# A change to a kernel

A Trainium2 kernel in raw Bass for eight cores. Each change is traced through the code before it is run; then its result is given, and at the end why.

## The inputs

From the reference program:

~~~python
D_MODEL = 1024
BATCH = 8
SEQ = 2048
DEPTH = 1
D_CONV = 1024
CONV_W = 3
N_HEADS = 16
HEAD_DIM = 64
N_KV = 4
GROUP = N_HEADS // N_KV
D_ATT = N_HEADS * HEAD_DIM
D_KV = N_KV * HEAD_DIM
CMP_LEN = 32
CMP_STRIDE = 16
CMP_HID = 128
SLC_LEN = 64
N_SEL = 8
WINDOW = 512
Q_BLOCK = 64
N_MIXERS = 2
NORM_EPS = 1e-6
SPLITS = (D_CONV, D_CONV, D_CONV, D_CONV,
          D_ATT,
          D_KV, D_KV, D_KV, D_KV, D_KV, D_KV,
          3 * N_HEADS,
          D_ATT,
          N_MIXERS * D_MODEL)
N_IN = 4 * D_CONV + 2 * D_ATT + 6 * D_KV + 3 * N_HEADS + N_MIXERS * D_MODEL
def setup_inputs(seed: int = 0) -> dict:
    key = jax.random.key(seed)
    ks = jax.random.split(key, 16)
    nrm = lambda k, shape, scale: jax.random.normal(k, shape, jnp.float32) * scale
    return {
        "x": nrm(ks[0], (BATCH, SEQ, D_MODEL), 1.0),
        "norm_w": 1.0 + nrm(ks[1], (DEPTH, D_MODEL), 0.02),
        "w_in": nrm(ks[2], (DEPTH, D_MODEL, N_IN), D_MODEL ** -0.5),
        "conv_w": nrm(ks[3], (DEPTH, CONV_W, D_CONV), CONV_W ** -0.5),
        "conv_b": nrm(ks[4], (DEPTH, D_CONV), 0.02),
        "cmp_pe_k": nrm(ks[5], (DEPTH, CMP_LEN, HEAD_DIM), 0.1),
        "cmp_pe_v": nrm(ks[6], (DEPTH, CMP_LEN, HEAD_DIM), 0.1),
        "cmp_w1_k": nrm(ks[7], (DEPTH, CMP_LEN * HEAD_DIM, CMP_HID), (CMP_LEN * HEAD_DIM) ** -0.5),
        "cmp_w2_k": nrm(ks[8], (DEPTH, CMP_HID, HEAD_DIM), CMP_HID ** -0.5),
        "cmp_w1_v": nrm(ks[9], (DEPTH, CMP_LEN * HEAD_DIM, CMP_HID), (CMP_LEN * HEAD_DIM) ** -0.5),
        "cmp_w2_v": nrm(ks[10], (DEPTH, CMP_HID, HEAD_DIM), CMP_HID ** -0.5),
        "w_proj_a": nrm(ks[11], (DEPTH, D_CONV, D_MODEL), D_CONV ** -0.5),
        "w_proj_b": nrm(ks[12], (DEPTH, D_ATT, D_MODEL), D_ATT ** -0.5),
        "w_out": nrm(ks[13], (DEPTH, D_MODEL, D_MODEL), D_MODEL ** -0.5),
        "final_norm_w": 1.0 + nrm(ks[14], (D_MODEL,), 0.02),
    }
~~~

## The kernel

This version passes the check below. Parts that the changes do not touch are left out, as marked.

~~~python
from collections import namedtuple
import ml_dtypes
import numpy as np
import concourse.bass as bass
import concourse.mybir as mybir
from concourse.bass_utils import run_bass_kernel_spmd
F32 = mybir.dt.float32
BF16 = mybir.dt.bfloat16
AF = mybir.ActivationFunctionType
ALU = mybir.AluOpType
D = 1024
T = 2048
# ... lines 13 to 19 stand in the diff
O_KC, O_VC, O_KS, O_VS, O_KW, O_VW = 5120, 5376, 5632, 5888, 6144, 6400
O_GN, O_ZB, O_GM = 6656, 6704, 7728
NCMP = 127
# ... lines 23 to 26 left out
def _consts():
    c = {}
    c["ident"] = np.eye(128, dtype=np.float32)
# ... lines 30 to 32 left out
    tt = np.arange(T)
# ... lines 34 to 42 left out
    kc = np.stack([np.concatenate([alc, np.zeros((24, NCMP)), NEG * (blk == 32 * tg - 1 + row)], 0) for tg in range(4)], 1)
# ... lines 44 to 63 left out
    vcc = np.concatenate([np.ones((NCMP, 1), np.float32), ov], 1)
    c["vcc"] = np.tile(vcc[:, None, :], (1, NG, 1))
# ... lines 66 to 68 left out
    F = np.where(forced, 100.0, np.where(j <= cur, 0.0, -100.0)).astype(np.float32)
    c["fimp"] = np.ascontiguousarray(F.reshape(16, 128, 32).transpose(1, 0, 2))
    return {n: np.ascontiguousarray(a).astype(ml_dtypes.bfloat16) for n, a in c.items()}
# ... lines 72 to 87 stand in the diff
        nonlocal n, unit, c, w
        tg = G % 4
        for pos, rs in enumerate(banks):
            pieces, off = [], 0
            for r in rs:
                lo, hi = (0, 3) if kind == "c" else (max(0, r), min(3, r + 4) if kind == "w" else 3)
                pieces.append(Piece(4 * tg + r, r, lo, hi, off))
                off += 128 * (hi - lo + 1)
            segs.setdefault(seg, []).append(
                Step(n, kind, G, G // 4, tg, hl, tuple(pieces), off, pos == 0, pos == len(banks) - 1, unit, c, w))
# ... lines 98 to 103 left out
    for hl in range(4):
        add(-1, "c", 0, hl, [(0,)])
    for G in range(16):
        tg = G % 4
        for hl in range(4):
            add(G, "w", G, hl, [(-1,), (0,), (-4, 1), (-3, 2), (-2, 3)] if tg else [(0,), (1, 3), (2,)])
        for hl in range(4):
            add(G, "s", G, hl, [(r,) for r in range(-4 * tg, 1)] + [(1, 3), (2,)])
            if G < 15:
                for nxt in ((0, 1), (2,), (3,), ())[hl]:
                    add(G, "c", G + 1, nxt, [(0,)])
    return segs
# ... lines 116 to 125 stand in the diff
        conv = []
        for _ in range(CONV_UNITS[G]):
            conv += [(kind, unit // 4, unit % 4) for kind in CONV_KINDS]
            unit += 1
        jobs = [("Q", G + 3, 0), ("Q", G + 3, 1)] if G + 3 < 16 else []
        jobs += conv
        if g + 1 < NG:
# ... lines 133 to 141 left out
        by_seg[G] = jobs
    assert unit == 32
    out, count, quota = [], {}, []
    for seg in sorted(by_seg):
# ... lines 146 to 162 stand in the diff
SEGS = _plan_steps()
# ... lines 164 to 171 stand in the diff
    nc = bass.Bass("TRN2", target_bir_lowering=False)
    dr = {}
    for n, s in list(_IN_SHAPES.items()) + list(_CONST_SHAPES.items()):
        dr[n] = nc.dram_tensor(n, s, BF16 if n in _CONST_SHAPES else F32, kind="ExternalInput").ap()
    out_d = nc.dram_tensor("out", [T, D], F32, kind="ExternalOutput").ap()
    a_d = nc.dram_tensor("scr_a", [8, 128, T], BF16, kind="Internal").ap().rearrange("k p t -> p k t")
# ... lines 178 to 184 stand in the diff
    total = 212000 // 32 * 32
    arena = nc.alloc_sbuf_tensor("s_arena", [128, total // 4], F32)
    base = nc.sbuf_base - total
    place = {"at": 0, "end": total}
    def ar(n, shp, dt):
        size = -(-int(np.prod(shp[1:])) * (4 if dt == F32 else 2) // 32) * 32
        t = nc.alloc_sbuf_tensor_at("s_" + n, shp, dt, offset=base + place["at"])
        place["at"] += size
        assert place["at"] <= place["end"], (n, place["at"], place["end"])
        return t
    hT = ar("hT", [128, 8, T], BF16)
    ident = ar("ident", [128, 128], BF16)
    cwT = ar("cwT", [128, 8, 3], F32)
    cbT = ar("cbT", [128, 8], F32)
    stat = ar("stat", [128, 112], F32)
    at_KS = place["at"]
    KSs = [ar("KS%d" % i, [128, T], BF16) for i in range(2)]
    KWs = [ar("KW%d" % i, [96, T], BF16) for i in range(2)]
    at_Q = place["at"]
    Q = ar("Q", [128, 4, T], BF16)
    at_V = place["at"]
    V2s = [ar("V2%d" % i, [128, 16, 2, 65], BF16) for i in range(2)]
    wa = [ar("wa%d" % i, [128, 8, 256], BF16) for i in range(4)]
    at_wc = place["at"]
    wc = [ar("wc%d" % i, [128, 8, 128], BF16) for i in range(8)]
# ... lines 210 to 214 left out
    KC = ar("KC", [128, 4, NG * NCMP], BF16)
    VC = ar("VC", [NCMP, NG, 97], BF16)
# ... lines 217 to 245 left out
    w1k = ar("w1k", [128, 16, 128], BF16)
    w1v = ar("w1v", [128, 16, 128], BF16)
    w2k = ar("w2k", [128, 64], BF16)
    w2v = ar("w2v", [128, 64], BF16)
    pek = ar("pek", [128, 16, 2], BF16)
    pev = ar("pev", [128, 16, 2], BF16)
    hids = [ar("hid%d" % i, [128, 128], BF16) for i in range(2)]
    wgn = ar("wgn", [128, 8, 48], BF16)
# ... lines 254 to 265 left out
    wt = [wslot("wt%d" % i, off, [128, 8, 256]) for i, off in enumerate(tail_at)]
    wos = [wslot("wo%d" % i, at_Q + 8192 * i, [128, 8, 512]) for i in range(2)]
# ... lines 268 to 281 left out
    sem = nc.alloc_semaphore
    l_id, l_cst, l_kcvc, l_aug, l_cw1, l_gn, l_nw, l_fnw = [sem("ld_" + n) for n in ("ident", "cst", "kcvc", "kaug", "w1", "wgn", "nw", "fnw")]
    l_x = [sem("ld_x%d" % i) for i in range(NX)]
    l_q = [sem("ld_qaug%d" % i) for i in range(4)]
    l_wa = [sem("ld_wa%d" % i) for i in range(4)]
    l_wc = [sem("ld_wc%d" % i) for i in range(8)]
    l_wt = [sem("ld_wt%d" % i) for i in range(16)]
    l_wo = sem("ld_wo")
    l_a = [sem("ld_a%d" % i) for i in range(2)]
    l_b = [sem("ld_b%d" % i) for i in range(2)]
    l_xr = [sem("ld_xr%d" % i) for i in range(3)]
    t_a = [sem("st_a%d" % i) for i in range(3)]
# ... lines 294 to 300 stand in the diff
    s_zt, s_zs, s_nq, s_oT = [sem(n) for n in ("z_tanh", "zsil", "Qsel", "obT")]
    s_has, s_u, s_y0, s_y1, s_y2, s_st, s_sz, s_yb, s_oa = [sem(n) for n in ("has", "u", "y_tap2", "y_tap1", "y_tap0", "sz_tanh", "sz", "y_gate", "out_a")]
    s_pb, s_pbe, s_cm, s_hid, s_c2, s_kcv = [sem(n) for n in ("pebias_mm", "pebias", "cmp_mm", "cmp_hid", "cmp2_mm", "KCVC")]
    s_S, s_exp, s_pv, s_O = [sem(n) for n in ("scores", "exp", "pv", "O_unit")]
    s_oc, s_r1, s_r2, s_ci, s_im = [sem(n) for n in ("O_cmp", "csum", "crecip", "cimp", "impacc")]
    s_impm, s_top, s_sel = [sem(n) for n in ("impm", "top8", "negw")]
    s_cf1, s_cf2, s_cf3 = sem("osum"), sem("orecip"), sem("ocoef")
# ... lines 308 to 321 stand in the diff
            return JOB["kc", 3, 3]
        kind, g = name
        return {"Q": JOB["Q", 4 * g + 3, 1], "KV": JOB["V", g, 3]}.get(kind) or JOB["z", 4 * g + 3, 1]
    def tcols(tg):
        return slice(tg * 512, (tg + 1) * 512)
    def read_out(j):
        return {"kc": (s_kce, 2 * j.i + 2), "Q": (s_q, 2 * j.i + 2), "K": (s_k, 2 * j.i + 2),
                "V": (s_v, j.i + 1), "z": (s_zs, j.i + 1), "n": (s_nq, 4 * j.i + 4), "o": (s_oT, j.i + 1),
                "h": (s_has, j.i + 1), "c": (s_u, j.i + 1), "a": (s_sz, j.i + 1), "b": (s_yb, j.i + 1)}[j.kind]
# ... lines 331 to 337 stand in the diff
        mm.then_inc(s_xT, 1)
    def pe_dense(jobs, ring):
        for pos, j in enumerate(jobs):
            bank = PS[j.slot]
            if pos >= ring:
# ... lines 343 to 349 stand in the diff
                    (slot, _), c0, tg = wa_at[("KC", "VC")[j.a // 2]], 128 * (j.a % 2), j.b
# ... lines 351 to 360 stand in the diff
                        mm.then_inc(s_job, 1)
                    yield
            elif j.kind == "V":
                slot = wa_at["KV", j.a][0]
                for i in range(4):
                    t0 = j.b * 512 + i * 128
                    for k in range(8):
                        mm = tensor.matmul(bank[:, 128 * i:128 * (i + 1)], hT[:, k, t0:t0 + 128], wa[slot][:, k, 128:256],
                                           start=(k == 0), stop=(k == 7))
                        if i == 3 and k == 7:
                            mm.then_inc(s_job, 1)
                        if k % 4 == 3:
# ... lines 373 to 379 stand in the diff
                        mm = tensor.matmul(bank[:, 256 * i:256 * (i + 1)], hT[:, k, t0:t0 + 128], wa[slot][:, k, :],
                                           start=(k == 0), stop=(k == 7))
# ... lines 382 to 385 left out
            elif j.kind == "n":
                tensor.wait_ge(s_sel, j.a + 1)
                for i in range(4):
                    mm = tensor.transpose(psbf(j.slot)[0:32, i * 128:(i + 1) * 128], negws[j.a % 2][:, i, :], ident[:, :])
# ... lines 390 to 401 left out
            else:
                s = 4 * (j.a % 2) + CONV_KINDS.index(j.kind)
                tensor.wait_ge(l_wc[s], 16 * (j.a // 2 + 1))
                for k in range(8):
                    mm = tensor.matmul(bank[:, :], wc[s][:, k, :], hT[:, k, tcols(j.b)], start=(k == 0), stop=(k == 7))
# ... lines 407 to 409 left out
    def pe_front():
        tensor.wait_ge(l_id, 16)
        for tt in range(4):
# ... lines 413 to 426 stand in the diff
            for k in range(8):
# ... lines 428 to 440 stand in the diff
            mm.then_inc(s_pb, 1)
        def second(e):
            tensor.wait_ge(s_hid, e + 1)
            if e >= 2:
                tensor.wait_ge(s_kcv, e - 1)
            if e % 2 == 0:
                tensor.matmul(PS[2][0:64, 0:NCMP], w2k[:, :], hids[0][:, 0:NCMP], start=True, stop=True).then_inc(s_c2, 1)
            else:
                tensor.matmul(PS[3][0:NCMP, 0:64], hids[1][:, 0:NCMP], w2v[:, :], start=True, stop=True).then_inc(s_c2, 1)
        for e in range(8):
            src, w1 = ((kcTs, w1k), (vcTs, w1v))[e % 2]
            for p in range(16):
                mm = tensor.matmul(PS[e % 2][:, 0:NCMP], w1[:, p, :], src[e // 2][:, (p % 8) // 2, p // 8:p // 8 + NCMP, p % 2],
                                   start=(p == 0), stop=(p == 15))
# ... lines 455 to 462 stand in the diff
            m = 32 * s.tg + 31
            mm = tensor.matmul(bank[0:m, :], KC[:, s.tg, s.g * NCMP:s.g * NCMP + m], Q[:, s.hl, q0:q0 + 512], start=True, stop=True)
        else:
            if s.kind == "s" and s.first:
                tensor.wait_ge(s_nq, 4 * s.G + s.hl + 1)
            K, rows = (KSs[s.g % 2], 128) if s.kind == "s" else (KWs[s.g % 2], 96)
# ... lines 469 to 479 left out
    def pe_pv(s):
# ... lines 481 to 488 left out
        if s.kind == "c":
            m = 32 * s.tg + 31
            for i in range(4):
                mm = tensor.matmul(acc[:, i * 97:(i + 1) * 97], P[0:m, i * 128:(i + 1) * 128], VC[0:m, s.g, :], start=True, stop=True)
        else:
            vb = 0 if s.kind == "s" else 1
            for p in s.pieces:
                for i in range(p.lo, p.hi + 1):
                    at = p.off + 128 * (i - p.lo)
# ... lines 498 to 504 stand in the diff
        tensor.wait_ge(l_aug, 16 * 4)
        tensor.wait_ge(s_zero, 4)
# ... lines 507 to 522 stand in the diff
        pe_pv(STEPS[-2])
        pe_pv(STEPS[-1])
    def pe_out(tt, banks):
        tensor.wait_ge(s_mix, 8 * (tt // 4 + 1))
        if tt == 0:
            tensor.wait_ge(l_wo, 16 * 2)
        if 1 <= tt <= 12:
            tensor.wait_ge(s_xadd, 2 * tt)
        for hf in range(2):
# ... lines 532 to 535 left out
    def pe_tail():
        tensor.wait_ge(s_exp, N_STEPS)
        tensor.wait_ge(s_O, 128)
        for j in DENSE[-2:]:
            tensor.wait_ge(*read_out(j))
        it = 0
        for tg in range(4):
            for c in range(8):
                for q, (blk, evac) in enumerate(((0, s_sg0), (2, s_m), (1, s_sg1), (3, s_mb))):
                    m = 4 * it + q
                    if m >= 6:
                        tensor.wait_ge((s_sg0, s_m, s_sg1, s_mb)[(m - 6) % 4], (m - 6) // 4 + 1)
                    if tg == 0 and c % 2 == 0:
                        tensor.wait_ge(l_wt[4 * (c // 2) + blk], 16)
                    if c == 0 and q == 1:
                        tensor.wait_ge(l_a[tg % 2], 16 * (tg // 2 + 1))
                    if c == 0 and q == 3:
                        tensor.wait_ge(l_b[tg % 2], 16 * (tg // 2 + 1))
                    for k in range(8):
                        src = (hT[:, k, tcols(tg)], tas[tg % 2][:, k, :], hT[:, k, tcols(tg)], tbs[tg % 2][:, k, :])[q]
                        mm = tensor.matmul(PS[m % 6][:, :], wt[4 * (c // 2) + blk][:, k, (c % 2) * 128:(c % 2 + 1) * 128], src,
                                           start=(k == 0), stop=(k == 7))
                    mm.then_inc(s_pt, 1)
                it += 1
                if tg == 0 and c == 3:
                    tensor.wait_ge(s_oT, 15)
                    for i in range(4):
                        tensor.wait_ge(s_ob, 60 + i + 1)
                        for cc in range(2):
                            mm = tensor.transpose(psbf(6)[:, cc * 512 + i * 128:cc * 512 + (i + 1) * 128],
                                                  obts[i][:, cc * 128:(cc + 1) * 128], ident[:, :])
                    mm.then_inc(s_job, 1)
                    tensor.wait_ge(s_oT, 16)
                if tg and c % 2 == 1:
                    pe_out(4 * (tg - 1) + c // 2, (6, 7))
        tensor.wait_ge(s_mix, 32)
        for i, banks in enumerate(((6, 7), (0, 1), (2, 3), (4, 5))):
            pe_out(12 + i, banks)
    def act_square(tt):
        scalar.wait_ge(l_x[tt % NX], 16 * (tt // NX + 1))
        scalar.activation(junk[:, :], xts[tt % NX][:, :], AF.Square, scale=1.0 / 32, accum_out=stat[:, tt:tt + 1]).then_inc(s_ms, 1)
        scalar.wait_ge(s_ms, tt + 1)
# ... lines 578 to 586 stand in the diff
        scalar.wait_ge(s_job, j.k + 1)
        if j.kind == "kc":
            dst = (kcTs, vcTs)[j.a // 2][2 * (j.a % 2) + 1]
            for e in range(2):
                scalar.copy(dst[64 * e:64 * e + 64, :, 32 * j.b:32 * j.b + 32, :].rearrange("d a c b -> d c a b"),
                            PS[j.slot][64:128, :].rearrange("d (c a b e) -> d c a b e", a=4, b=2, e=2)[:, :, :, :, e]).then_inc(s_kco, 1)
        elif j.kind == "Q":
            for h in range(2):
                scalar.activation(Q[0:64, 2 * j.b + h, tcols(j.a % 4)], PS[j.slot][64 * h:64 * h + 64, :], AF.Copy, scale=0.125).then_inc(s_q, 1)
        elif j.kind == "z":
            if j.i >= 2:
                scalar.wait_ge(s_zs, j.i - 1)
            scalar.activation(zth[j.i % 2][:, :], PS[j.slot][:, :], AF.Tanh, scale=0.5).then_inc(s_zt, 1)
        elif j.kind == "h":
            if j.i >= 2:
                scalar.wait_ge(s_u, j.i - 1)
            scalar.copy(has[j.i % 2][:, :], PS[j.slot][:, :]).then_inc(s_has, 1)
        elif j.kind == "a":
            if j.i >= 2:
# ... lines 606 to 628 stand in the diff
        scalar.wait_ge(s_pbe, 2)
        for e in range(8):
            scalar.wait_ge(s_cm, e + 1)
# ... lines 632 to 638 stand in the diff
            scalar.wait_ge(s_S, s.n + 1)
            P, bank = Pbs[s.n % 4], PS[s.n % 3]
# ... lines 641 to 645 left out
            while pos < len(DENSE) and DENSE[pos].n < s.n:
                act_job(DENSE[pos])
# ... lines 648 to 650 left out
    def act_tail():
        scalar.wait_ge(s_oa, 32)
        scalar.wait_ge(s_zs, 32)
        def mean_square(tt):
            scalar.wait_ge(s_xadd, 2 * tt + 2)
            scalar.activation(junk2[:, :], xr[tt % 3][:, :], AF.Square, scale=1.0 / 32, accum_out=stat[:, 50 + tt:51 + tt]).then_inc(s_fs, 1)
            scalar.wait_ge(s_fs, tt + 1)
            scalar.activation(stat[:, 70 + tt:71 + tt], stat[:, 50 + tt:51 + tt], AF.Sqrt, bias=EPS).then_inc(s_fq, 1)
        it = 0
        for tg in range(4):
# ... lines 661 to 671 left out
        for tt in range(11, 16):
            mean_square(tt)
    def dve_xn(tt):
        vector.wait_ge(s_rt, tt + 1)
        vector.reciprocal(stat[:, 32 + tt:33 + tt], stat[:, 16 + tt:17 + tt]).then_inc(s_rs, 1)
        vector.wait_ge(s_rs, tt + 1)
        if tt >= 4:
            vector.wait_ge(s_xT, tt - 3)
        vector.scalar_tensor_tensor(out=xns[tt % 4][:, :], in0=xts[tt % NX][:, :], scalar=stat[:, 32 + tt:33 + tt],
                                    in1=nwb[:, :], op0=ALU.mult, op1=ALU.mult).then_inc(s_xn, 1)
    def dve_job(j):
# ... lines 683 to 700 left out
        if j.kind == "kc":
            dst = (kcTs, vcTs)[j.a // 2][2 * (j.a % 2)]
            for e in range(2):
                vector.tensor_copy(dst[64 * e:64 * e + 64, :, 32 * j.b:32 * j.b + 32, :].rearrange("d a c b -> d c a b"),
                                   PS[j.slot][0:64, :].rearrange("d (c a b e) -> d c a b e", a=4, b=2, e=2)[:, :, :, :, e]).then_inc(s_kce, 1)
        elif j.kind == "K":
            vector.tensor_copy(KSs[j.a % 2][0:64, tcols(j.b)], PS[j.slot][0:64, :]).then_inc(s_k, 1)
            vector.tensor_copy(KWs[j.a % 2][0:64, tcols(j.b)], PS[j.slot][64:128, :]).then_inc(s_k, 1)
        elif j.kind == "V":
            vector.tensor_copy(V2s[j.a % 2][:, 4 * j.b:4 * j.b + 4, :, 0:64],
                               PS[j.slot][:, :].rearrange("p (i b d) -> p i b d", i=4, b=2)).then_inc(s_v, 1)
        elif j.kind == "n":
            for hl in range(4):
                vector.tensor_copy(Q[96:128, hl, tcols(j.a % 4)], psbf(j.slot)[0:32, 0:512]).then_inc(s_nq, 1)
        elif j.kind == "o":
            dve_obt(j.a, j.slot)
        elif j.kind == "c":
            o, ct, p = 2 + j.b * 512, j.a, j.i % 2
            vector.wait_ge(s_has, j.i + 1)
            vector.tensor_tensor(u[:, o:o + 512], PS[j.slot][:, :], has[p][:, :], op=ALU.mult).then_inc(s_u, 1)
# ... lines 721 to 723 left out
            vector.tensor_scalar(y[p][:, :], u[:, o:o + 512], cwT[:, ct, 2:3], cbT[:, ct:ct + 1], op0=ALU.mult, op1=ALU.add).then_inc(s_y0, 1)
# ... lines 725 to 730 left out
        elif j.kind == "b":
            p = j.i % 2
            vector.wait_ge(s_y2, j.i + 1)
            vector.tensor_tensor(y[p][:, :], PS[j.slot][:, :], y[p][:, :], op=ALU.mult).then_inc(s_yb, 1)
# ... lines 735 to 738 left out
            vector.tensor_tensor(oas[j.i % 3][:, :], y[p][:, :], sz[p][:, :], op=ALU.mult).then_inc(s_oa, 1)
    def dve_obt(G, slot):
# ... lines 741 to 759 stand in the diff
            vector.wait_ge(s_c2, 2 * g + 1)
            vector.tensor_copy(KC[0:64, :, g * NCMP:(g + 1) * NCMP],
                               PS[2][0:64, 0:NCMP].unsqueeze(1).to_broadcast([64, 4, NCMP])).then_inc(s_kcv, 1)
            vector.wait_ge(s_c2, 2 * g + 2)
            vector.tensor_copy(VC[:, g, 0:64], PS[3][0:NCMP, 0:64]).then_inc(s_kcv, 1)
    def dve_cmp(s):
# ... lines 766 to 769 left out
        vector.tensor_copy(O_sts[s.G % 2][:, 0, :, s.hl, :], acc[:, :, 0:65]).then_inc(s_oc, 1)
# ... lines 771 to 777 left out
        if s.hl:
            vector.wait_ge(s_ci, c + 1)
            if s.hl > 1:
                vector.wait_ge(s_im, 3 * s.G + s.hl - 1)
# ... lines 782 to 810 left out
    def dve_attention():
# ... lines 812 to 819 left out
        pos = 0
# ... lines 821 to 831 left out
    def dve_residual(tt):
# ... lines 833 to 835 left out
        for hf in range(2):
            cols = slice(hf * 512, (hf + 1) * 512)
            vector.tensor_tensor(xr[tt % 3][:, cols], PS[banks[hf]][:, :], xr[tt % 3][:, cols], op=ALU.add).then_inc(s_xadd, 1)
    def dve_final(tt):
        vector.wait_ge(s_fq, tt + 1)
        vector.reciprocal(stat[:, 90 + tt:91 + tt], stat[:, 70 + tt:71 + tt]).then_inc(s_fr, 1)
# ... lines 842 to 847 left out
    def dve_tail():
        vector.wait_ge(l_fnw, 16)
        it = 0
        for tg in range(4):
            for c in range(8):
# ... lines 853 to 867 left out
                if tg == 0 and c == 3:
                    vector.wait_ge(s_job, len(JOBS) + 1)
# ... lines 870 to 873 left out
        for tt in range(11, 16):
            dve_final(tt - 1)
# ... lines 876 to 925 stand in the diff
        gpsimd.wait_ge(s_cf3, G + 1)
        for i in range(4):
# ... lines 928 to 941 left out
            if G:
                gpsimd.wait_ge(s_job, JOB["o", G - 1, 0].k + 1)
# ... lines 944 to 958 stand in the diff
            if G == 0:
                load_conv(1)
            for ct in range(2, 8):
                if JOB["b", ct - 2, 3].seg + 1 == G:
                    load_conv(ct)
# ... lines 964 to 967 left out
            if G == 13:
                gpsimd.wait_ge(s_job, JOB["Q", 15, 1].k + 1)
# ... lines 970 to 976 left out
        load_tail(14)
        pool_combine(15)
# ... lines 979 to 985 stand in the diff
            sync.wait_ge(s_S, SEG_END[G - 4])
        sync.dma_start(out=Q[96:128, :, tcols(s)], in_=dr["stair"][:, tcols(s)].unsqueeze(1).to_broadcast([32, 4, 512])).then_inc(l_q[s], 16)
        sync.dma_start(out=Q[64:72, :, tcols(s)], in_=dr["qal"][:, 4 * (G // 4):4 * (G // 4) + 4, tcols(s)]).then_inc(l_q[s], 16)
    def sp_front():
        def load_x(tt):
            if tt >= NX:
                sync.wait_ge(s_xn, tt - NX + 1)
            sync.dma_start(out=xts[tt % NX][:, :], in_=xv[tt]).then_inc(l_x[tt % NX], 16)
        sync.dma_start(out=ident[:, :], in_=dr["ident"]).then_inc(l_id, 16)
        load_x(0)
        sync.dma_start(out=nwb[:, :], in_=dr["nw_b"]).then_inc(l_nw, 16)
        for tt in range(1, 5):
            load_x(tt)
        sync.dma_start(out=tri[:, :, :], in_=dr["tri"]).then_inc(l_cst, 16)
        sync.dma_start(out=fimp[:, :, :], in_=dr["fimp"]).then_inc(l_cst, 16)
        sync.dma_start(out=cwT[:, :, :], in_=dr["conv_wT"]).then_inc(l_cst, 16)
        sync.dma_start(out=cbT[:, :], in_=dr["conv_bT"]).then_inc(l_cst, 16)
        for tt in range(5, 16):
# ... lines 1004 to 1014 stand in the diff
            if G + 3 < 16:
                sp_qaug(G + 3)
            for j in DENSE:
                if j.seg == G and j.kind == "b":
                    sync.wait_ge(s_oa, j.i + 1)
                    sync.dma_start(out=a_d[:, j.a, tcols(j.b)], in_=oas[j.i % 3][:, :]).then_inc(t_a[j.i % 3], 16)
                elif j.seg == G and j.kind == "o":
# ... lines 1022 to 1036 left out
    def sp_tail():
# ... lines 1038 to 1049 left out
        sync.dma_start(out=fnw[:, :], in_=dr["fnw_b"]).then_inc(l_fnw, 16)
# ... lines 1051 to 1059 left out
        for tt in range(16):
            if tt == 4:
                sp_load_a(3)
                sp_load_b(3)
            store(tt)
            if tt + 3 < 16:
# ... lines 1066 to 1072 stand in the diff
    sp_front(), sp_attention(), sp_tail()
    return nc
_NC_CACHE = {}
# ... lines 1076 to 1091 stand in the diff
    return shared
def kernel(**inputs):
    key = "main"
# ... lines 1095 to 1097 left out
    shared = _host_inputs(inputs)
    x = np.asarray(inputs["x"], dtype=np.float32)
# ... lines 1100 to 1106 left out
~~~

## The check

Each version is built for the chip and then run in the instruction-level simulator with its race detector on. The run must end, and the outputs must be finite and agree with the reference within bounds. A version can fail by a data race, a semaphore race, a deadlock, NaN or inf, wrong values, a read of memory that it has not written, or a refusal by the build. The simulator fills memory that was never written with NaN and refuses most reads of bytes that still belong to an earlier tile.

## Change 1, to the kernel above

~~~diff
--- before.py
+++ after.py
@@ -13,7 +13,6 @@
 NH = 16
 NG = 4
 HD = 64
-N_IN = 9776
 NEG = -30000.0
 EPS = 1e-6
 O_HA, O_B, O_C, O_ZA, O_Q = 0, 1024, 2048, 3072, 4096
@@ -72,16 +71,19 @@
 _CONST_SHAPES = {"ident": [128, 128], "tri": [128, 2, 128], "kaug_s": [64, T], "kaug_w": [32, T],
                  "kaug_c": [64, 4, NG * NCMP], "stair": [32, T], "qal": [8, NH, T], "vcc": [NCMP, NG, 33],
                  "fimp": [128, 16, 32]}
-_IN_SHAPES = {"x": [T, D], "w_in": [D, N_IN], "nw_b": [128, D], "conv_wT": [128, 8, 3], "conv_bT": [128, 8],
-              "peT_k": [64, 64], "peT_v": [64, 64], "w1k": [2048, 128], "w1v": [2048, 128],
-              "w2k": [128, 64], "w2v": [128, 64], "wpa": [D, D], "wpb": [D, D], "wo": [D, D], "fnw_b": [128, D]}
+_IN_SHAPES = {"x": [T, D], "nw_b": [128, D], "conv_wT": [128, 8, 3], "conv_bT": [128, 8],
+              "w_att": [14, 128, 8, 256], "w_conv": [8, 4, 128, 8, 128], "w_tail": [4, 4, 128, 8, 256], "w_gn": [128, 8, 48],
+              "wo": [2, 128, 8, 512], "pe_k": [128, 16, 2], "pe_v": [128, 16, 2], "w1k": [128, 16, 128], "w1v": [128, 16, 128],
+              "w2k": [128, 64], "w2v": [128, 64], "fnw_b": [128, D]}
 NX = 10
 Step = namedtuple("Step", "n kind G g tg hl pieces width first last unit c w")
 Piece = namedtuple("Piece", "kt r lo hi off")
 Job = namedtuple("Job", "k seg kind a b i n slot")
 CONV_UNITS = [0, 2, 2, 3, 0, 2, 2, 3, 0, 2, 2, 3, 1, 3, 3, 4]
-O_CONV = {"h": O_HA, "c": O_C, "a": O_ZA, "b": O_B}
 CONV_KINDS = "hcab"
+WA_BLOCKS = ["KC", "VC", ("Q", 0), ("KV", 0), ("Z", 0)]
+for _g in range(1, NG):
+    WA_BLOCKS += [("KV", _g), ("Q", _g), ("Z", _g)]
 def _plan_steps():
     segs, n, unit, c, w = {}, 0, 0, 0, 0
     def add(seg, kind, G, hl, banks):
@@ -116,10 +118,10 @@
 def _parts(kind):
     return 4 if kind == "n" else 8
 def _plan_jobs(segs):
-    by_seg = {-1: []}
-    by_seg[-1] += [("kc", p, tg) for tg in range(4) for p in range(4)]
-    by_seg[-1] += [("Q", tg, h) for tg in range(3) for h in range(2)]
-    by_seg[-1] += [(kind, 0, tg) for tg in range(4) for kind in "KV"]
+    by_seg = {-2: [], -1: [(kind, 0, tg) for tg in range(4) for kind in "KV"]}
+    for tg in range(4):
+        by_seg[-2] += [("kc", p, tg) for p in range(4)]
+        by_seg[-2] += [("Q", tg, h) for h in range(2)] if tg < 3 else []
     unit = 0
     for G in range(16):
         g, tg = G // 4, G % 4
@@ -146,17 +148,14 @@
         steps = segs.get(seg, [])
         total = sum(_parts(kind) for kind, _, _ in by_seg[seg])
         given = [(total * (i + 1)) // len(steps) for i in range(len(steps))]
-        if seg >= 0:
-            quota += [g1 - g0 for g0, g1 in zip([0] + given, given)]
-        else:
-            quota += [0] * len(steps)
+        quota += [g1 - g0 for g0, g1 in zip([0] + given, given)]
         done = 0
         for pos, (kind, a, b) in enumerate(by_seg[seg]):
             done += _parts(kind)
-            at = -1 if seg < 0 else steps[[x >= done for x in given].index(True)].n
-            n_front = len(by_seg[-1])
+            at = -1 if seg == -2 else steps[[x >= done for x in given].index(True)].n
+            n_front = len(by_seg[-2])
             k = len(out)
-            slot = 2 + k % 4 if seg < 0 else 6 + (k - n_front) % 2
+            slot = 2 + k % 4 if seg == -2 else 6 + (k - n_front) % 2
             out.append(Job(k, seg, kind, a, b, count.get(kind, 0), at, slot))
             count[kind] = count.get(kind, 0) + 1
     return out, quota
@@ -164,8 +163,8 @@
 STEPS = [s for seg in sorted(SEGS) for s in SEGS[seg]]
 N_STEPS = len(STEPS)
 JOBS, QUOTA = _plan_jobs(SEGS)
-FRONT = [j for j in JOBS if j.seg < 0]
-DENSE = [j for j in JOBS if j.seg >= 0]
+FRONT = [j for j in JOBS if j.seg == -2]
+DENSE = [j for j in JOBS if j.seg > -2]
 JOB = {(j.kind, j.a, j.b): j for j in JOBS}
 SEG_END = {seg: SEGS[seg][-1].n + 1 for seg in SEGS}
 def build_nc():
@@ -178,7 +177,6 @@
     b_d = nc.dram_tensor("scr_b", [8, 128, T], BF16, kind="Internal").ap().rearrange("k p t -> p k t")
     xv = dr["x"].rearrange("(tt p) d -> tt p d", p=128)
     ov = out_d.rearrange("(tt p) d -> tt p d", p=128)
-    wv = {n: dr[n].rearrange("(kt p) c -> p kt c", p=128) for n in ("w_in", "wpa", "wpb", "wo")}
     tensor, scalar, vector, gpsimd, sync = nc.tensor, nc.scalar, nc.vector, nc.gpsimd, nc.sync
     PS = [nc.alloc_psum_tensor("psb%d" % i, [128, 512], F32) for i in range(8)]
     psbf = lambda i: PS[i][:, :].bitcast(BF16)
@@ -294,7 +292,7 @@
     t_b = [sem("st_b%d" % i) for i in range(2)]
     t_out = [sem("st_out%d" % i) for i in range(2)]
     s_zero, s_cw = sem("zero_rows"), sem("conv_w_half")
-    s_ms, s_rt, s_rs, s_xn, s_xT, s_hT = [sem(n) for n in ("meansq", "rms", "rrms", "xn", "xT", "hT")]
+    s_ms, s_rt, s_rs, s_xn, s_xT, s_hTe, s_hTo = [sem(n) for n in ("meansq", "rms", "rrms", "xn", "xT", "hT_even", "hT_odd")]
     s_gn, s_gat = sem("gn_mm"), sem("gates")
     s_job = sem("dense_mm")
     s_kce, s_kco, s_q, s_k, s_v = [sem(n) for n in ("kcvc_even", "kcvc_odd", "Q", "KSKW", "V2")]
@@ -308,14 +306,9 @@
     s_pr, s_o1, s_o2, s_ob = [sem(n) for n in ("prod", "o_add1", "o_add2", "obt")]
     s_pt, s_sg0, s_sg1, s_m, s_mb, s_mix = [sem(n) for n in ("tail_mm", "sig0", "sig1", "mix_a", "mix_b", "mixT")]
     s_po, s_xadd, s_fs, s_fq, s_fr, s_fo = [sem(n) for n in ("out_mm", "resid", "fmeansq", "frms", "frrms", "fout")]
-    wa_blocks = ["KC", "VC", ("Q", 0), ("KV", 0), ("Z", 0)]
-    for g in range(1, NG):
-        wa_blocks += [("KV", g), ("Q", g), ("Z", g)]
-    wa_at = {name: (i % 4, i // 4 + 1) for i, name in enumerate(wa_blocks)}
-    def wa_loads(i):
-        return sum(4 if wa_blocks[m][0] == "KV" else 1 for m in range(i % 4, i + 1, 4))
+    wa_at = {name: (i % 4, i // 4 + 1) for i, name in enumerate(WA_BLOCKS)}
     def wa_last_job(i):
-        name = wa_blocks[i]
+        name = WA_BLOCKS[i]
         if name == "KC":
             return JOB["kc", 1, 3]
         if name == "VC":
@@ -331,7 +324,7 @@
     def pe_transpose_x(tt):
         tensor.wait_ge(s_xn, tt + 1)
         if tt >= 2:
-            tensor.wait_ge(s_hT, tt - 1)
+            tensor.wait_ge((s_hTe, s_hTo)[tt % 2], tt // 2)
         pv = psbf(tt % 2)
         for k in range(8):
             mm = tensor.transpose(pv[:, k * 128:(k + 1) * 128], xns[tt % 4][:, k * 128:(k + 1) * 128], ident[:, :])
@@ -343,7 +336,7 @@
                 tensor.wait_ge(*read_out(jobs[pos - ring]))
                 if jobs[pos - ring].kind == "kc":
                     tensor.wait_ge(s_kco, 2 * jobs[pos - ring].i + 2)
-            elif j.seg == 0 and pos < 2:
+            elif j.seg > -2 and pos < 2:
                 tensor.wait_ge(s_gat, 2)
             if j.kind in ("kc", "Q", "K"):
                 if j.kind == "kc":
@@ -351,10 +344,10 @@
                     tensor.wait_ge(l_wa[slot], 16)
                 elif j.kind == "Q":
                     (slot, _), c0, tg = wa_at["Q", j.a // 4], 128 * j.b, j.a % 4
-                    tensor.wait_ge(l_wa[slot], 16 * wa_loads(wa_blocks.index(("Q", j.a // 4))))
+                    tensor.wait_ge(l_wa[slot], 16 * wa_at["Q", j.a // 4][1])
                 else:
                     (slot, _), c0, tg = wa_at["KV", j.a], 0, j.b
-                    tensor.wait_ge(l_wa[slot], 16 * wa_loads(wa_blocks.index(("KV", j.a))))
+                    tensor.wait_ge(l_wa[slot], 16 * wa_at["KV", j.a][1])
                 for k in range(8):
                     mm = tensor.matmul(bank[:, :], wa[slot][:, k, c0:c0 + 128], hT[:, k, tcols(tg)], start=(k == 0), stop=(k == 7))
                     if k == 7:
@@ -373,7 +366,7 @@
                             yield
             elif j.kind == "z":
                 slot = wa_at["Z", j.a // 4][0]
-                tensor.wait_ge(l_wa[slot], 16 * wa_loads(wa_blocks.index(("Z", j.a // 4))))
+                tensor.wait_ge(l_wa[slot], 16 * wa_at["Z", j.a // 4][1])
                 for i in range(2):
                     t0 = (j.a % 4) * 512 + j.b * 256 + i * 128
                     for k in range(8):
@@ -413,14 +406,16 @@
             pe_transpose_x(tt)
         dense = pe_dense(FRONT, 4)
         for tg in range(4):
-            tensor.wait_ge(s_hT, 4 * tg + 4)
+            tensor.wait_ge(s_hTe, 2 * tg + 2)
+            tensor.wait_ge(s_hTo, 2 * tg + 2)
             for q in range(4):
                 for _ in range(8):
                     next(dense)
                 if tg < 3:
                     pe_transpose_x(4 * tg + 4 + q)
-        for _ in dense:
-            pass
+            if tg < 3:
+                for _ in range(16):
+                    next(dense)
     def pe_gates():
         tensor.wait_ge(l_gn, 16)
         for tt in range(16):
@@ -428,13 +423,12 @@
                 mm = tensor.matmul(PS[6 + tt // 8][:, (tt % 8) * 48:(tt % 8 + 1) * 48], hT[:, k, tt * 128:(tt + 1) * 128],
                                    wgn[:, k, :], start=(k == 0), stop=(k == 7))
             mm.then_inc(s_gn, 1)
-    def pe_compress():
-        tensor.wait_ge(l_cw1, 16 * 8)
+    def pe_compress(dense):
+        pe_gates()
+        tensor.wait_ge(l_cw1, 16 * 6)
         tensor.wait_ge(s_kce, 32)
         tensor.wait_ge(s_kco, 32)
         tensor.wait_ge(s_q, 12)
-        tensor.wait_ge(s_k, 8)
-        tensor.wait_ge(s_v, 4)
         for which, (w1, pe_) in enumerate(((w1k, pek), (w1v, pev))):
             for p in range(16):
                 mm = tensor.matmul(PS[4 + which][:, 0:2], w1[:, p, :], pe_[:, p, :], start=(p == 0), stop=(p == 15))
@@ -455,8 +449,11 @@
             mm.then_inc(s_cm, 1)
             if e:
                 second(e - 1)
-        pe_gates()
+        for _ in range(8):
+            next(dense)
         second(7)
+        for _ in range(8):
+            next(dense)
     def pe_scores(s):
         bank, q0 = PS[s.n % 3], s.tg * 512
         if s.kind == "c":
@@ -498,7 +495,7 @@
                     mm = tensor.matmul(acc[:, i * 65:(i + 1) * 65], P[:, at:at + 128], V2s[s.g % 2][:, p.kt, vb, :],
                                        start=(s.first and p.off == 0 and i == p.lo), stop=(s.last and i == p.hi), skip_group_check=True)
         mm.then_inc(s_pv, 1)
-    def pe_attention():
+    def pe_attention(dense):
         tensor.wait_ge(s_kcv, 8)
         tensor.wait_ge(l_kcvc, 16 * 2)
         tensor.wait_ge(l_cst, 16 * 4)
@@ -507,16 +504,15 @@
         tensor.wait_ge(s_pbe, 2)
         tensor.wait_ge(s_q, 12)
         tensor.wait_ge(l_q[0], 16 * 2)
-        dense = pe_dense(DENSE, 2)
         for s in STEPS:
             if s.G < 15 and s.kind == "w" and s.first and s.hl == 0:
                 tensor.wait_ge(l_q[(s.G + 1) % 4], 16 * 2 * ((s.G + 1) // 4 + 1))
                 tensor.wait_ge(s_q, 4 * (s.G + 2))
-            if s.kind == "w" and s.first and s.hl == 0 and s.tg == 0:
-                tensor.wait_ge(s_k, 8 * (s.g + 1))
-                tensor.wait_ge(s_v, 4 * (s.g + 1))
+            if s.kind == "w" and s.first and s.hl == 0:
+                tensor.wait_ge(s_k, 8 * s.g + 2 * s.tg + 2)
+                tensor.wait_ge(s_v, 4 * s.g + s.tg + 1)
             pe_scores(s)
-            for _ in range(QUOTA[s.n]):
+            for _ in range(QUOTA[s.n] - (16 if s.n == 0 else 0)):
                 next(dense)
             if s.n >= 2:
                 pe_pv(STEPS[s.n - 2])
@@ -578,9 +574,7 @@
         scalar.activation(stat[:, 16 + tt:17 + tt], stat[:, tt:tt + 1], AF.Sqrt, bias=EPS).then_inc(s_rt, 1)
     def act_hT(tt):
         scalar.wait_ge(s_xT, tt + 1)
-        scalar.copy(hT[:, :, tt * 128:(tt + 1) * 128], psbf(tt % 2).rearrange("p (k t) -> p k t", k=8)).then_inc(s_hT, 1)
-        if tt + 3 < 16:
-            act_square(tt + 3)
+        scalar.copy(hT[:, :, tt * 128:(tt + 1) * 128], psbf(0).rearrange("p (k t) -> p k t", k=8)).then_inc(s_hTe, 1)
     def act_job(j):
         if j.kind in ("K", "V", "n", "o", "c", "b"):
             return
@@ -606,23 +600,36 @@
                 scalar.wait_ge(s_oa, j.i - 1)
             scalar.activation(sz[j.i % 2][:, :], PS[j.slot][:, :], AF.Tanh, scale=0.5).then_inc(s_st, 1)
     def act_front():
-        for tt in range(3):
+        scalar.wait_ge(l_id, 16)
+        scalar.activation(stat[:, 111:112], ident[:, 0:1], AF.Sqrt)
+        for tt in range(4):
             act_square(tt)
-        for tt in range(4):
-            act_hT(tt)
+            if tt == 2:
+                act_hT(0)
+        act_square(4)
+        act_hT(2)
+        act_square(5)
+        act_square(6)
+        at = 0
         for tg in range(4):
             for q in range(4):
-                act_job(FRONT[4 * tg + q])
-                if tg < 3:
+                act_job(FRONT[at])
+                at += 1
+                if tg < 3 and q % 2 == 0:
                     act_hT(4 * tg + 4 + q)
-        for j in FRONT[16:]:
-            act_job(j)
+                if 4 * tg + q + 7 < 16:
+                    act_square(4 * tg + q + 7)
+            if tg < 3:
+                act_job(FRONT[at])
+                act_job(FRONT[at + 1])
+                at += 2
     def act_gates():
         for hf in range(2):
             scalar.wait_ge(s_gn, 8 * hf + 8)
             scalar.activation(gates[:, 8 * hf:8 * hf + 8, :], PS[6 + hf][:, 0:384].rearrange("p (t c) -> p t c", t=8),
                               AF.Sigmoid).then_inc(s_gat, 1)
     def act_compress():
+        act_gates()
         for which in range(2):
             scalar.wait_ge(s_pb, which + 1)
             scalar.copy(stat[:, 48 + which:49 + which], PS[4 + which][:, 0:1]).then_inc(s_pbe, 1)
@@ -632,7 +639,6 @@
             if e >= 2:
                 scalar.wait_ge(s_c2, e - 1)
             scalar.activation(hids[e % 2][:, 0:NCMP], PS[e % 2][:, 0:NCMP], AF.Silu, bias=stat[:, 48 + e % 2:49 + e % 2]).then_inc(s_hid, 1)
-        act_gates()
     def act_attention():
         pos = 0
         for s in STEPS:
@@ -741,19 +747,26 @@
         if G >= 2:
             vector.wait_ge(t_b[G % 2], 16 * (G // 2))
         vector.tensor_copy(obs[G % 2][:, :, :], psbf(slot).rearrange("p (j t) -> p j t", j=2)).then_inc(s_oT, 1)
+    def dve_hT(tt):
+        vector.wait_ge(s_xT, tt + 1)
+        vector.tensor_copy(hT[:, :, tt * 128:(tt + 1) * 128], psbf(1).rearrange("p (k t) -> p k t", k=8)).then_inc(s_hTo, 1)
     def dve_front():
         vector.wait_ge(l_nw, 16)
-        dve_xn(0)
-        dve_xn(1)
-        for tt in range(4):
-            dve_xn(tt + 2)
+        for tt in range(6):
+            dve_xn(tt)
+            if tt in (2, 4):
+                dve_hT(tt - 1)
+        at = 0
         for tg in range(4):
             for q in range(4):
-                dve_job(FRONT[4 * tg + q])
-                if tg < 3 and 4 * tg + q + 6 < 16:
+                dve_job(FRONT[at])
+                at += 1
+                if 4 * tg + q + 6 < 16:
                     dve_xn(4 * tg + q + 6)
-        for j in FRONT[16:]:
-            dve_job(j)
+                if tg < 3 and q % 2:
+                    dve_hT(4 * tg + 4 + q)
+            if tg < 3:
+                at += 2
     def dve_compress():
         vector.wait_ge(l_kcvc, 16 * 2)
         for g in range(NG):
@@ -876,50 +889,32 @@
             dve_residual(tt)
         dve_final(15)
     def load_wa(i):
-        name = wa_blocks[i]
         if i >= 4:
             gpsimd.wait_ge(s_job, wa_last_job(i - 4).k + 1)
-        if name in ("KC", "VC"):
-            off = O_KC if name == "KC" else O_VC
-            gpsimd.dma_start(out=wa[i % 4][:, :, :], in_=wv["w_in"][:, :, off:off + 256]).then_inc(l_wa[i % 4], 16)
-        elif name[0] == "KV":
-            for q, off in enumerate((O_KS, O_KW, O_VS, O_VW)):
-                off += 64 * name[1]
-                gpsimd.dma_start(out=wa[i % 4][:, :, 64 * q:64 * q + 64], in_=wv["w_in"][:, :, off:off + 64]).then_inc(l_wa[i % 4], 16)
-        else:
-            off = (O_Q if name[0] == "Q" else O_ZB) + 256 * name[1]
-            gpsimd.dma_start(out=wa[i % 4][:, :, :], in_=wv["w_in"][:, :, off:off + 256]).then_inc(l_wa[i % 4], 16)
+        gpsimd.dma_start(out=wa[i % 4][:, :, :], in_=dr["w_att"][i]).then_inc(l_wa[i % 4], 16)
     def load_conv(ct):
         for i, kind in enumerate(CONV_KINDS):
             s = 4 * (ct % 2) + i
             if ct >= 2:
                 gpsimd.wait_ge(s_job, JOB[kind, ct - 2, 3].k + 1)
-            off = O_CONV[kind] + 128 * ct
-            gpsimd.dma_start(out=wc[s][:, :, :], in_=wv["w_in"][:, :, off:off + 128]).then_inc(l_wc[s], 16)
+            gpsimd.dma_start(out=wc[s][:, :, :], in_=dr["w_conv"][ct, i]).then_inc(l_wc[s], 16)
     def load_tail(i):
-        cp, kind = i // 4, i % 4
-        src, off = (("w_in", O_GM), ("w_in", O_GM + D), ("wpa", 0), ("wpb", 0))[kind]
-        gpsimd.dma_start(out=wt[i][:, :, :], in_=wv[src][:, :, off + 256 * cp:off + 256 * cp + 256]).then_inc(l_wt[i], 16)
+        gpsimd.dma_start(out=wt[i][:, :, :], in_=dr["w_tail"][i // 4, i % 4]).then_inc(l_wt[i], 16)
     def pool_front():
-        load_wa(0)
-        load_wa(1)
+        gpsimd.wait_ge(l_x[0], 16)
+        for i in range(3):
+            load_wa(i)
         gpsimd.memset(Q[64:96, 0:2, :], 0.0).then_inc(s_zero, 1)
         gpsimd.memset(Q[64:96, 2:4, :], 0.0).then_inc(s_zero, 1)
-        gpsimd.wait_ge(s_xn, 6)
-        load_wa(2)
-        load_wa(3)
-        gpsimd.dma_start(out=w1k[:, :, :], in_=dr["w1k"].rearrange("(p q) h -> q p h", q=128)).then_inc(l_cw1, 16)
-        gpsimd.dma_start(out=w1v[:, :, :], in_=dr["w1v"].rearrange("(p q) h -> q p h", q=128)).then_inc(l_cw1, 16)
-        gpsimd.dma_start(out=w2k[:, :], in_=dr["w2k"]).then_inc(l_cw1, 16)
-        gpsimd.dma_start(out=w2v[:, :], in_=dr["w2v"]).then_inc(l_cw1, 16)
-        for pe_, name in ((pek, "peT_k"), (pev, "peT_v")):
-            for e in range(2):
-                gpsimd.dma_start(out=pe_[64 * e:64 * e + 64, :, :],
-                                 in_=dr[name].rearrange("d (p e c) -> d p e c", e=2, c=2)[:, :, e, :]).then_inc(l_cw1, 16)
-        gpsimd.dma_start(out=wgn[:, :, :], in_=wv["w_in"][:, :, O_GN:O_GN + 48]).then_inc(l_gn, 16)
         for i, V2 in enumerate(V2s):
             gpsimd.wait_ge(s_zero, 2 + i)
             gpsimd.memset(V2[:, :, :, 64:65], 1.0).then_inc(s_zero, 1)
+        gpsimd.wait_ge(s_xn, 8)
+        gpsimd.dma_start(out=wgn[:, :, :], in_=dr["w_gn"]).then_inc(l_gn, 16)
+        for tile, name in ((pek, "pe_k"), (pev, "pe_v"), (w1k, "w1k"), (w1v, "w1v"), (w2k, "w2k"), (w2v, "w2v")):
+            gpsimd.dma_start(out=tile[...], in_=dr[name]).then_inc(l_cw1, 16)
+        load_wa(3)
+        load_conv(0)
         gpsimd.wait_ge(s_zero, 4)
     def pool_combine(G):
         O_st, tg = O_sts[G % 2], G % 4
@@ -944,15 +939,13 @@
             gpsimd.tensor_tensor(obts[i][:, :], o4[:, :], zsil[G % 2][:, i, :], op=ALU.mult).then_inc(s_ob, 1)
     def pool_attention():
         for G in range(16):
-            for i in range(4, len(wa_blocks)):
+            for i in range(4, len(WA_BLOCKS)):
                 old = wa_last_job(i - 4)
                 if old.kind != "Q" and max(0, old.seg + 1) == G:
                     load_wa(i)
-            if G == 0:
-                load_conv(0)
-            else:
+            if G:
                 pool_combine(G - 1)
-            for i in range(4, len(wa_blocks)):
+            for i in range(4, len(WA_BLOCKS)):
                 old = wa_last_job(i - 4)
                 if old.kind == "Q" and old.seg == G:
                     load_wa(i)
@@ -979,7 +972,7 @@
         gpsimd.wait_ge(s_pv, N_STEPS)
         load_tail(15)
         for hf in range(2):
-            gpsimd.dma_start(out=wos[hf][:, :, :], in_=wv["wo"][:, :, 512 * hf:512 * hf + 512]).then_inc(l_wo, 16)
+            gpsimd.dma_start(out=wos[hf][:, :, :], in_=dr["wo"][hf]).then_inc(l_wo, 16)
     def sp_qaug(G):
         s = G % 4
         if G >= 4:
@@ -1004,11 +997,12 @@
             load_x(tt)
         sync.dma_start(out=KC[64:128, :, :], in_=dr["kaug_c"]).then_inc(l_kcvc, 16)
         sync.dma_start(out=VC[:, :, 64:97], in_=dr["vcc"]).then_inc(l_kcvc, 16)
+        sync.wait_ge(s_zero, 2)
+        sp_qaug(0)
         for i in range(2):
+            sync.dma_start(out=KWs[i][64:96, :], in_=dr["kaug_w"]).then_inc(l_aug, 16)
             sync.dma_start(out=KSs[i][64:128, :], in_=dr["kaug_s"]).then_inc(l_aug, 16)
-            sync.dma_start(out=KWs[i][64:96, :], in_=dr["kaug_w"]).then_inc(l_aug, 16)
-        sync.wait_ge(s_zero, 2)
-        for G in range(3):
+        for G in range(1, 3):
             sp_qaug(G)
     def sp_attention():
         for G in range(16):
@@ -1066,7 +1060,8 @@
                 load_x(tt + 3)
         for i in range(2):
             sync.wait_ge(t_out[i], 16 * 8)
-    pe_front(), pe_compress(), pe_attention(), pe_tail()
+    dense_parts = pe_dense(DENSE, 2)
+    pe_front(), pe_compress(dense_parts), pe_attention(dense_parts), pe_tail()
     act_front(), act_compress(), act_attention(), act_tail()
     dve_front(), dve_compress(), dve_attention(), dve_tail()
     pool_front(), pool_attention()
@@ -1076,16 +1071,34 @@
 def _host_inputs(inputs):
     f = lambda a: np.ascontiguousarray(np.asarray(a, dtype=np.float32))
     l = 0
+    w_in = f(inputs["w_in"][l])
+    def block(w, c0, n):
+        return w[:, c0:c0 + n].reshape(-1, 128, n).transpose(1, 0, 2)
+    def attention_block(name):
+        if name == "KC":
+            return block(w_in, O_KC, 256)
+        if name == "VC":
+            return block(w_in, O_VC, 256)
+        kind, g = name
+        if kind == "KV":
+            return np.concatenate([block(w_in, off + 64 * g, 64) for off in (O_KS, O_KW, O_VS, O_VW)], 2)
+        return block(w_in, (O_Q if kind == "Q" else O_ZB) + 256 * g, 256)
+    def bias(pe):
+        pe = np.asarray(pe).T.reshape(64, 16, 2).transpose(2, 0, 1).reshape(128, 16)
+        return f(np.repeat(pe[:, :, None], 2, axis=2))
+    tail = [(w_in, O_GM), (w_in, O_GM + D), (f(inputs["w_proj_a"][l]), 0), (f(inputs["w_proj_b"][l]), 0)]
     shared = {
-        "w_in": f(inputs["w_in"][l]),
+        "w_att": f(np.stack([attention_block(name) for name in WA_BLOCKS])),
+        "w_conv": f(np.stack([np.stack([block(w_in, off + 128 * ct, 128) for off in (O_HA, O_C, O_ZA, O_B)]) for ct in range(8)])),
+        "w_tail": f(np.stack([np.stack([block(w, off + 256 * cp, 256) for w, off in tail]) for cp in range(4)])),
+        "w_gn": f(block(w_in, O_GN, 48)),
+        "wo": f(np.stack([block(f(inputs["w_out"][l]), 512 * hf, 512) for hf in range(2)])),
         "nw_b": f(np.broadcast_to(np.asarray(inputs["norm_w"][l])[None, :], (128, D))),
         "conv_wT": f(np.asarray(inputs["conv_w"][l]).reshape(3, 8, 128).transpose(2, 1, 0)),
         "conv_bT": f(np.asarray(inputs["conv_b"][l]).reshape(8, 128).T),
-        "peT_k": f(np.repeat(np.asarray(inputs["cmp_pe_k"][l]).T, 2, axis=1)),
-        "peT_v": f(np.repeat(np.asarray(inputs["cmp_pe_v"][l]).T, 2, axis=1)),
-        "w1k": f(inputs["cmp_w1_k"][l]), "w1v": f(inputs["cmp_w1_v"][l]),
+        "pe_k": bias(inputs["cmp_pe_k"][l]), "pe_v": bias(inputs["cmp_pe_v"][l]),
+        "w1k": f(block(np.asarray(inputs["cmp_w1_k"][l]), 0, 128)), "w1v": f(block(np.asarray(inputs["cmp_w1_v"][l]), 0, 128)),
         "w2k": f(inputs["cmp_w2_k"][l]), "w2v": f(inputs["cmp_w2_v"][l]),
-        "wpa": f(inputs["w_proj_a"][l]), "wpb": f(inputs["w_proj_b"][l]), "wo": f(inputs["w_out"][l]),
         "fnw_b": f(np.broadcast_to(np.asarray(inputs["final_norm_w"])[None, :], (128, D))),
     }
     shared.update(_consts())
~~~

### Trace

1. Hunks in order.
   - `N_IN` goes. `_IN_SHAPES` gets pre-blocked weights. `O_CONV` goes. `WA_BLOCKS` becomes global.
   - `_plan_jobs`: seg -2 holds 16 kc and 6 Q jobs; seg -1 holds the 8 K/V jobs of g=0 with quota. FRONT and DENSE are re-cut.
   - `s_hT` splits into `s_hTe` and `s_hTo`; `l_wa` counts drop to one DMA per load.
   - `pe_front`, `pe_gates`, `pe_compress`, `pe_attention`: banks 0-7, dense parts shared by one generator, weaker `s_k`/`s_v` waits.
   - ACT and DVE fronts: DVE takes odd `hT` tiles. ACT gates move first; a warm-up Sqrt writes `stat[:,111]`.
   - Pool loads are reordered, SP aug loads reordered, the host blocks the weights.

2. Plan. Seg -2 has no steps, so `given` is empty and nothing is divided by zero; `at = -1`. FRONT is k=0..21, on banks 2+k%4. Seg -1 has four c steps (n=0..3) and 8 jobs of 8 parts: `given` = 16, 32, 48, 64, so each quota is 16 and jobs K,V of tg i get n=i. DENSE starts at k=22 on bank 6, then 7. The 8 moved jobs keep parity, so the tail's use of `psbf(6)` is unmoved, and `len(JOBS)` is the same.

3. Host layouts. `block` gives `[p, kt, c]`, the old `"(kt p) c -> p kt c"`. For w1k, `[q,p,h]` = w1[128p+q,h], as before. For the bias, old column 4p+2e+c of the doubled array is pe[2p+e]; new `reshape(64,16,2).transpose(2,0,1)` gives row 64e+d, column p, the same value, repeated twice. KV concatenates KS, KW, VS, VW in the old order; conv order h,c,a,b maps to O_HA, O_C, O_ZA, O_B. The tail order matches `blk` 0..3. `WA_BLOCKS` has 5+9=14 entries, matching `[14,...]`. Values agree.

4. Load counts. Each `load_wa(i)` adds 16 to `l_wa[i % 4]`, and `wa_at` gives i//4+1: Q0 is (2,1), Z0 (0,2), KV2 (0,3). V jobs follow K on PE, which made the wait. `l_cw1` gets six DMAs and PE waits `16 * 6`. The casts from fp32 stay on GpSimd, which the Trainium skill's DMA page requires of a casting DMA. Closed.

5. Front, first trips: can ACT, DVE and PE block each other? ACT: sq0, sq1, sq2, hT0, sq3, sq4, hT2, sq5, sq6. DVE: xn0, xn1, xn2, hT1, xn3, xn4, hT3, xn5. PE: transposes 0..3, where transpose 2 waits `s_hTe`>=1 and 3 waits `s_hTo`>=1. hT0 needs xn0 only; xn3 needs sq3, after hT0; hT2 needs transpose 2, which needs xn2 and hT0; hT3 needs transpose 3, which needs xn3 and hT1. No cycle. PE then waits 2 and 2: tiles 0..3.

6. Middle trips. tg=0: ACT does job0, hT4, sq7; job1, sq8; job2, hT6, sq9; job3, sq10; then Q jobs 4, 5. DVE does job0, xn6; job1, xn7, hT5; job2, xn8; job3, xn9, hT7. PE does job0, T4, job1, T5, job2, T6, job3, T7, Q, Q. T6 needs xn6 and `s_hTe`>=3 (hT4); T7 needs xn7 and `s_hTo`>=3 (hT5). xn9 needs sq9, after hT6, after T6. Job at pos 8 waits `s_q`>=2, which ACT gives after sq10; sq10's tile load waits `s_xn`>=1. At tg=2 DVE ends with xn15, then hT13 and hT15; ACT with hT12 and hT14. At tg=3 PE waits 8 and 8. The `at` indices visit 0-3, 6-9, 12-15, 18-21 for kc. All orders close.

7. Bank 0 is read only by ACT and bank 1 only by DVE; each rewrite waits on the reader's own count. `xns[tt%4]` still waits `s_xT`>=tt-3. Splitting the semaphore is what keeps each count from mixing engines. Column 111 of `stat` (width 112) is not among the columns other printed lines use (up to 105), and ident is waited on by `l_id`.

8. Pool. `gpsimd.wait_ge(l_x[0], 16)`: could load 10, a reload, meet it? Load 10 waits `s_xn`>=1, which follows load 0 through ACT and DVE, so 16 always means load 0. Then wa 0..2, memsets, and `s_xn`>=8: xn7 needs kc jobs 0 and 1, which need wa[0], already issued. No cycle. `load_conv(0)` now precedes the front's end; the old one came after a wait of `s_job`>=30. `wc` comes from plain `ar` calls, but whether a front tile overlaps it is in lines left out (217-265). The same lines decide whether `gates`, now written before compression, shares bytes with a compression tile.

9. Compression. Gates write banks 6 and 7, unused by FRONT. `s_kce` 32, `s_kco` 32 and `s_q` 12 cover all 22 evacuations before banks 4, 5 and 0-3 are reused. The first two dense jobs (K tg0 on bank 6, V tg0 on 7) wait `s_gat`>=2, from `act_gates`, now first in `act_compress`. ACT reaches it after its last front job. The 16 `next` calls are subtracted at n=0, so quota is spent exactly.

10. Attention. At G, PE waits `s_k`>=8g+2tg+2 and `s_v`>=4g+tg+1: K and V up to tile tg. Pieces have kt = 4tg+r with r<=3, so no later tile is read; writes to tile tg+1 are disjoint. `l_aug` still waits all four.

11. Is a two-jobs-per-step pace with ring 2 safe? PE: S0; S1, K1 V1 (needs K0, V0 read out); S2, K2 V2 (needs K1, V1 read out), pv0; S3, K3 V3, pv1. K and V are evacuated only by DVE. If DVE waits for pv0 in `dve_cmp` before reading jobs with n<=1, PE and DVE block for ever. If it handles step n-2 after jobs with n smaller than the current step, iteration 2 reads K0, V0, K1, V1 and then waits pv0, which closes. The deciding loop (lines 821-831) is left out. Elsewhere quota is near 2 per step, so an unseen loop without slack would have had no trouble there.

12. In its first loop Pool G=0 loads 4, 5 and 7; the last of these waits V(0,3), `s_job`>=30, issued at step 3 without Pool's help. SP places Q aug rows after `s_zero`>=2, both Q memsets. The `tile[...]` index is new in the printed lines; nothing printed settles it.

13. Weighing. No printed line shows a fault. The riskiest new access is the K/V evacuation of seg -1 inside attention, guarded by `read_out` on PE, with the DVE side unseen; a deadlock there ranks first among possible faults, an overlap of `wc` or `gates` next. Layouts, counts and front order all close, so the forecast is a pass with that reserve.

Verdict before the run: it passes the check (chance of passing: 68 in 100).

### Result

The version passed the check. It also gave the right result on a Trainium2 chip.

## Why change 1 passed

A near version failed with a data race:

~~~text
RaceCondition: Serialization hazard (Pool instruction with Q7 core 0 writing SBUF partitions 64-79 then Pool instruction with Q7 core 4 writing SBUF partitions 64-79): the earlier instruction is Pool instruction #9 and engine Pool is only synchronized with Pool instructions through #4 when the current instruction issues; two Q7 cores both reading, or both writing, the same 16 SBUF partitions at the same time can corrupt data and hang the Pool engine (seen on trn2 hardware). Make the Pool engine wait for the earlier instruction's completion before it issues the current one.
Earlier instruction:
[cut]
~~~

From that version to this one:

~~~diff
--- before.py
+++ after.py
@@ -908,4 +908,5 @@
         gpsimd.memset(Q[64:96, 2:4, :], 0.0).then_inc(s_zero, 1)
         for i, V2 in enumerate(V2s):
+            gpsimd.wait_ge(s_zero, 2 + i)
             gpsimd.memset(V2[:, :, :, 64:65], 1.0).then_inc(s_zero, 1)
         gpsimd.wait_ge(s_xn, 8)
~~~

The near version breaks in `pool_front`. The change takes the DMA starts and `gpsimd.wait_ge(s_xn, 6)` out from between the two `Q` memsets and the `V2` memsets. What still separates them is `gpsimd.wait_ge(s_zero, 2 + i)`, which change 1 leaves standing.

The rule comes from the message: two Pool Q7 cores may not both write the same 16 SBUF partitions without a completion wait between. The Trainium skill's GPSIMD page adds that consecutive Pool instructions are not a barrier between cores. Cores count from the operand's start partition. `Q[64:96, ...]` starts at 64, so core 0 writes 64-79 and core 1 writes 80-95. `V2[:, :, :, 64:65]` starts at 0, so cores 4 and 5 write those same partitions. The bytes differ; the partitions do not.

Both `Q` memsets add 1 to `s_zero`, and the first `V2` memset waits for 2. The near version lacks just that line, and its message shows core 0 then core 4 writing 64-79. The names are cut, but the missing line orders only the `Q` memsets before the `V2` memsets and one `V2` memset before the other. Of these only a `Q` memset followed by a `V2` memset puts core 0 and then core 4 on 64-79, so instruction #9 is a `Q` memset. The earlier passing kernel had the same wait; its `s_xn` wait would not have ordered Pool against its own memsets.

The trace in hindsight. The forecast was right. The deciding place was passed over: step 8 says only "Then wa 0..2, memsets, and `s_xn`>=8" and never tests the `s_zero` waits between Pool instructions. Steps 5, 6 and 9 close the front's cross-engine order and the bank reuse with correct counts. Step 13 names the K/V evacuation as riskiest, not the Pool cores. Steps 8, 11 and 13 rest on left-out lines; step 11 gives the DVE order only as a condition. The pass settles the doubts on `wc`, `gates`, `tile[...]` and the two-job pace for the simulator. The chip run gave the right result as well.

To carry over. When a change moves code between Pool instructions whose operands start at different partitions, map each Q7 core from the start partition and check for a completion wait wherever two different cores meet the same 16 partitions, even when the bytes differ.
